# A change to a kernel

A Trainium2 kernel in Tile for eight cores. Each change is traced through the code before it is run; then its result is given, and at the end why.

## The inputs

From the reference program:

~~~python
D_MODEL = 4096
BATCH = 1
SEQ = 256
DEPTH = 1
HEAD_DIM = 128
N_HEADS = D_MODEL // HEAD_DIM
N_HEADS_A = N_HEADS // 2
N_HEADS_B = N_HEADS - N_HEADS_A
D_A = N_HEADS_A * HEAD_DIM
D_B = N_HEADS_B * HEAD_DIM
D_MIX = D_A + D_B
DILATED_PATTERNS = ((128, 1), (512, 4), (2048, 16))
Q_BLOCK = 128
NSA_KV_HEADS = 2
NSA_GROUP = N_HEADS_B // NSA_KV_HEADS
D_KV_B = NSA_KV_HEADS * HEAD_DIM
CMP_BLOCK = 32
CMP_STRIDE = 16
CMP_HIDDEN = 2 * HEAD_DIM
SLC_BLOCK = 64
SLC_TOP = 16
SLC_LOCAL = 2
WIN_B = 512
NORM_EPS = 1e-6
kernel_name = 'hybrid_dilated_nsa_block'
_drawn_inputs = setup_float32
def setup_float32(seed: int = 0) -> dict:
    key = jax.random.key(0)
    ks = jax.random.split(key, 14)
    d_in = sum(_in_widths())
    f = CMP_BLOCK * HEAD_DIM
    nrm = jax.random.normal
    return {
        'x': nrm(ks[0], (BATCH, SEQ, D_MODEL), jnp.float32),
        'norm_g': 1.0 + 0.02 * nrm(ks[1], (DEPTH, D_MODEL), jnp.float32),
        'w_in': nrm(ks[2], (DEPTH, D_MODEL, d_in), jnp.float32) * D_MODEL ** -0.5,
        'cmp_k_pe': 0.1 * nrm(ks[3], (DEPTH, CMP_BLOCK, HEAD_DIM), jnp.float32),
        'cmp_k_w1': nrm(ks[4], (DEPTH, f, CMP_HIDDEN), jnp.float32) * f ** -0.5,
        'cmp_k_w2': nrm(ks[5], (DEPTH, CMP_HIDDEN, HEAD_DIM), jnp.float32) * CMP_HIDDEN ** -0.5,
        'cmp_v_pe': 0.1 * nrm(ks[6], (DEPTH, CMP_BLOCK, HEAD_DIM), jnp.float32),
        'cmp_v_w1': nrm(ks[7], (DEPTH, f, CMP_HIDDEN), jnp.float32) * f ** -0.5,
        'cmp_v_w2': nrm(ks[8], (DEPTH, CMP_HIDDEN, HEAD_DIM), jnp.float32) * CMP_HIDDEN ** -0.5,
        'out_g_a': 1.0 + 0.02 * nrm(ks[9], (DEPTH, D_A), jnp.float32),
        'out_g_b': 1.0 + 0.02 * nrm(ks[10], (DEPTH, D_B), jnp.float32),
        'w_out': nrm(ks[11], (DEPTH, D_MIX, D_MODEL), jnp.float32) * D_MIX ** -0.5,
        'final_g': 1.0 + 0.02 * nrm(ks[12], (D_MODEL,), jnp.float32),
    }
def setup_float32(seed=0):
    import zlib
    import numpy as np
    out = dict(_drawn_inputs(seed))
    spreads = {}
    factors = {'norm_g': 3.205,
     'cmp_k_pe': 8.0,
     'out_g_a': 30.867,
     'out_g_b': 32.096,
     'final_g': 8.297,
     'cmp_v_pe': 5.465}
    for name, (base, spread) in spreads.items():
        noise = np.random.default_rng([zlib.crc32(name.encode()), seed]).standard_normal(out[name].shape)
        drawn = base * np.exp(spread * noise) if base else spread * noise
        out[name] = jnp.asarray(drawn.astype(out[name].dtype))
    for name, factor in factors.items():
        out[name] = (out[name] * factor).astype(out[name].dtype)
    return out
def setup_inputs():
    return {k: jnp.asarray(v).astype(jnp.bfloat16) for k, v in setup_float32(0).items()}
~~~

## The kernel

This version passes the check below. Parts that the changes do not touch are left out, as marked.

~~~python
import math
import numpy as np
import concourse.bass as bass
from concourse import mybir
from concourse.libnrt import PhysicalAddress, get_dma_mask_from_physical, logical_to_physical_core_id
F32 = mybir.dt.float32
BF16 = mybir.dt.bfloat16
ALU = mybir.AluOpType
ACT = mybir.ActivationFunctionType
AX = mybir.AxisListType
ET = mybir.EngineType
NEG = -1.0e30
EPS = 1e-6
QA, KA, VA, ZA, QB, KV, ZB, GB = 0, 2048, 4096, 6144, 8192, 10240, 11776, 13824
CORES = ("core_a", "core_b", "hbm")
def input_shard_spec():
    return {
        "x": (None, None, CORES),
        "norm_g": (None, CORES),
        "cmp_k_pe": (None, CORES, None),
        "cmp_k_w1": (None, CORES, None),
        "cmp_v_pe": (None, CORES, None),
        "cmp_v_w1": (None, CORES, None),
        "out_g_a": (None, CORES),
        "out_g_b": (None, CORES),
        "w_out": (None, None, CORES),
        "final_g": (CORES,),
    }
def _slopes():
    sl = (2.0 ** (-8.0 * np.arange(1, 17) / 16)).astype(np.float32).reshape(8, 1, 2)
    return np.ascontiguousarray(np.broadcast_to(sl, (8, 128, 2)))
def kernel(tc, ins, outs):
    nc = tc.nc
    x, w_in, w_out, out = ins["x"], ins["w_in"], ins["w_out"], outs[0]
    sl_np = _slopes()
    sl_d = nc.inline_tensor(sl_np, name="slope_const")
    pe_, dve, act, pool, sp = nc.tensor, nc.vector, nc.scalar, nc.gpsimd, nc.sync
    groups = [list(range(8))]
    with (
        tc.sbuf_pool(name="sb", bufs=1) as sb,
        tc.sbuf_pool(name="wp", bufs=33) as wp,
        tc.sbuf_pool(name="tmp", bufs=3) as tp,
        tc.psum_pool(name="ps", bufs=8) as pp,
        tc.manual_schedule(),
    ):
        def bank(dt=F32):
            t = pp.tile([128, 512 if dt == F32 else 1024], dt, name="bank", tag="bank")
            return t
        xn = sb.tile([128, 2, 512], BF16, name="xn")
        ng = sb.tile([128, 4], BF16, name="ng")
        x_s = [sb.tile([128, 130 if p == 3 else 128], F32, name=f"x_s{p}") for p in range(4)]
        x_all = [sb.tile([128, 8, 130 if p == 3 else 128], F32, name=f"x_all{p}") for p in range(4)]
        idf = sb.tile([128, 128], F32, name="idf")
        idb = sb.tile([128, 128], BF16, name="idb")
        onesb = sb.tile([128, 128], BF16, name="onesb")
        rows = sb.tile([128, 128], BF16, name="rows")
        hg = sb.tile([128, 4, 128], BF16, name="hg")
        pc = sb.tile([128, 4, 128], BF16, name="pc")
        cols = sb.tile([128, 12], F32, name="cols")
        mA = sb.tile([128, 384], F32, name="mA")
        mC = sb.tile([128, 2, 15], F32, name="mC")
        cend = sb.tile([128, 2, 15], F32, name="cend")
        rvis = sb.tile([128, 2], F32, name="rvis")
        slp = sb.tile([128, 2], F32, name="slp")
        jrow = sb.tile([128, 384], F32, name="jrow")
        mB = sb.tile([128, 384], F32, name="mB")
        biasA = sb.tile([128, 2, 384], F32, name="biasA")
        biasB = sb.tile([128, 2, 384], F32, name="biasB")
        biasC = sb.tile([128, 2, 30], F32, name="biasC")
        warm = sb.tile([128, 512], BF16, name="warm")
        rr = sb.tile([128, 2], F32, name="rr")
        mhalf = sb.tile([128, 2], F32, name="mhalf")
        R = sb.tile([128, 256], F32, name="R")
        gates = sb.tile([128, 2, 6], F32, name="gates")
        w1 = sb.tile([128, 2, 4, 256], BF16, name="w1")
        w2 = sb.tile([128, 2, 2, 128], BF16, name="w2")
        gfr = sb.tile([128, 512], BF16, name="gfr")
        gfin = sb.tile([128, 512], BF16, name="gfin")
        gin = sb.tile([128, 4, 48], BF16, name="gin")
        g_s = sb.tile([128, 8, 12], F32, name="g_s")
        g_all = sb.tile([128, 8, 12], F32, name="g_all")
        kv_s = sb.tile([128, 2, 192], BF16, name="kv_s")
        kv_all = sb.tile([128, 2, 1536], BF16, name="kv_all")
        kvg = sb.tile([128, 2, 4, 128], BF16, name="kvg")
        kwT = sb.tile([128, 2, 256], BF16, name="kwT")
        cT = sb.tile([128, 2, 2, 272], BF16, name="cT")
        rl = sb.tile([128, 2, 4, 30], BF16, name="rl")
        h_s = sb.tile([128, 120], F32, name="h_s")
        h_all = sb.tile([128, 8, 120], F32, name="h_all")
        kcmpT = sb.tile([128, 15], BF16, name="kcmpT")
        vcmp = sb.tile([128, 128], BF16, name="vcmp")
        qbT = sb.tile([128, 2, 256], BF16, name="qbT")
        qaT = sb.tile([128, 2, 256], BF16, name="qaT")
        kaT = sb.tile([128, 2, 256], BF16, name="kaT")
        va = sb.tile([128, 2, 256], BF16, name="va")
        I32 = mybir.dt.int32
        cntA, dist, dmod = biasA[:, 1, :], biasA[:, 0, :].bitcast(I32), biasB[:].bitcast(I32)
        oT = sb.tile([128, 2, 256], F32, name="oT")
        hitA = oT[:].rearrange("p a c -> p (a c)")[:, 0:384]
        y_s = [sb.tile([128, 130], F32, name=f"y_s{i}") for i in range(4)]
        y_all = [sb.tile([128, 8, 130], F32, name=f"y_all{i}") for i in range(4)]
        rab = sb.tile([128, 2, 2], F32, name="rab")
        tmpo = sb.tile([128, 2, 512], F32, name="tmpo")
        ss_s = [sb.tile([128, 2 + 3 * i], F32, name=f"ss_s{i}") for i in range(2)]
        ss_all = [sb.tile([128, 8, 2 + 3 * i], F32, name=f"ss_all{i}") for i in range(2)]
        u_all = [sb.tile([128, 8, 128], F32, name=f"u_all{i}") for i in range(4)]
        shared = [t[:] for t in x_all] + [kv_all[:], h_all[:], g_all[:]] + [t[:] for t in y_all] + [t[:] for t in u_all] + [t[:] for t in ss_all]
        with tc.collective(replica_groups=groups, shared_outs=shared, sems=16) as cc:
            dve.memset(warm[:], 0.0)
            dve.memset(rows[:], 0.0)
            pool.memset(idf[:], 1.0)
            pool.affine_select(out=idf[:], in_=idf[:], pattern=[[-1, 128]], compare_op=ALU.is_equal,
                               fill=0.0, base=0, channel_multiplier=1)
            pool.tensor_copy(idb[:], idf[:])
            def after(inst, first, reason):
                tc.add_manual_dep(
                    inst.ins, first.ins.name,
                    mybir.DependencyInfo(mybir.DependencyClass.Sync, mybir.DependencyReason.DATA),
                    reason=reason)
            last = []
            DEPTH = 4
            def dma(out_ap, in_ap, paced=True):
                d = sp.dma_start(out=out_ap, in_=in_ap)
                if paced:
                    if len(last) >= DEPTH:
                        after(d, last[-DEPTH], "pace")
                    last.append(d)
                return d
            def kslice(t, i):
                return t.rearrange("(r q p) c -> q p r c", q=4, p=128)[i // 2, :, 4 * (i % 2):4 * (i % 2) + 4, :]
            def wtile():
                return wp.tile([128, 4, 262], BF16, name="wc", tag="wc")
            def wload(c0, i):
                t = wtile()
                dma(t[:, :, 0:256], kslice(w_in[0, :, bass.ds(c0, 256)], i))
                return t
            apid = act.partition_id()
            sp.dma_start(out=xn[:, :, 0:128], in_=x[0, :, 0:128].rearrange("(t p) c -> p t c", p=128))
# ... lines 139 to 142 left out
            first = {ET.SP: sp.snap((8 - pid) >> 3)}
            vhalf = nc.s_assert_within(vpid >> 2, 0, 1, skip_runtime_bounds_check_because="core index is below 8")
            p512 = sp.snap(pid * 512)
            p256 = sp.snap(pid * 256)
# ... lines 147 to 158 left out
            def warmup(n):
                for _ in range(n):
                    pe_.matmul(wbank[:], warm[:, 0:128], warm[:], start=True, stop=True)
            warmup(4)
            def xpiece(p):
                tx = bank(BF16)
                for tt in range(2):
                    pe_.transpose(tx[:, tt * 128:(tt + 1) * 128], xn[:, tt, p * 128:(p + 1) * 128], idb[:])
                return dve.tensor_tensor(out=x_s[p][:, 0:128].bitcast(BF16), in0=tx[:, 0:256],
                                         in1=ng[:, p:p + 1].to_broadcast([128, 256]), op=ALU.mult)
            ev0 = xpiece(0)
# ... lines 170 to 173 left out
            for tt in range(2):
                junk = tp.tile([128, 512], BF16, name="junk", tag="junk")
                act.activation(out=junk[:], in_=xn[:, tt, :], func=ACT.Square,
                               accum_out=x_s[3][:, 128 + tt:129 + tt])
            due = {}
            def bcast(i, dst, src, pat, dep=None, more=False, kind="repeat"):
                inc = cc.remote_dma_broadcast_einops(dst, src, remote_sem=cc.sems[i], **{kind: pat})
                if dep is not None:
                    after(cc.last_trigger, dep, "order on the DMA engines")
                due.setdefault(i, []).append((inc, dst))
                if not more:
                    cc.wait_inc(cc.sems[i], sum(n for n, _ in due[i]), acquire=[d for _, d in due[i]])
            for i in range(8):
                for a, c0 in enumerate((p256 + VA, p256 + QB, p256 + KA, p256 + QA)):
                    if i or a > 0:
                        if i == 0 and a == 1:
                            dma(qb0[:, 2:4, 0:256], kslice(w_in[0, :, bass.ds(c0, 256)], 0)[:, 2:4, :])
                            after(last[-1], ev0, "after the first piece")
                            wA[a].append(qb0)
                        else:
                            wA[a].append(wload(c0, i))
                        if i == 4 and a == 1:
                            dma(slp[:], sl_d[bass.ds(pid, 1), :, :].rearrange("o p c -> p (o c)"), False)
                        if i == 3 and a == 2:
                            dma(gin[:], w_in[0, bass.ds(p512, 512), GB:GB + 48].rearrange("(q p) c -> p q c", p=128), False)
            def consts_0():
                pool.memset(onesb[:], 1.0)
                pool.memset(mhalf[:], -0.5)
                pool.memset(hg[:], 0.0)
                pool.memset(gfr[:], 0.0)
                pool.memset(pc[:], 0.0)
                pool.iota(jrow[:, 0:128], pattern=[[1, 128]], base=0, channel_multiplier=0,
                          allow_small_or_imprecise_dtypes=True)
                pool.iota(jrow[:, 128:384], pattern=[[1, 256]], base=0, channel_multiplier=0,
                          allow_small_or_imprecise_dtypes=True)
                pool.memset(mB[:], 0.0)
                pool.affine_select(out=mB[:, 0:128], in_=mB[:, 0:128], pattern=[[-1, 128]],
                                   compare_op=ALU.is_ge, fill=NEG, base=0, channel_multiplier=1)
                pool.affine_select(out=mB[:, 128:384], in_=mB[:, 128:384], pattern=[[-1, 256]],
                                   compare_op=ALU.is_ge, fill=NEG, base=128, channel_multiplier=1)
                pool.iota(dist[:, 0:128], pattern=[[-1, 128]], base=1024, channel_multiplier=1)
                pool.iota(dist[:, 128:384], pattern=[[-1, 256]], base=1024 + 128, channel_multiplier=1)
                pool.iota(cend[:], pattern=[[0, 2], [16, 15]], base=31, channel_multiplier=0,
                          allow_small_or_imprecise_dtypes=True)
                pool.memset(mC[:], 0.0)
                pool.affine_select(out=mC[:], in_=mC[:], pattern=[[128, 2], [-16, 15]], compare_op=ALU.is_ge, fill=NEG,
                                   base=-31, channel_multiplier=1)
                pool.memset(rvis[:], 1.0)
                pool.affine_select(out=rvis[:], in_=rvis[:], pattern=[[128, 2]], compare_op=ALU.is_ge, fill=0.0,
                                   base=-31, channel_multiplier=1)
            def xcast(p):
                bcast(p, x_all[p][:], x_s[p][:], "R p c -> S p R c", last_x[(0, 4, 11, 18)[p]] if p else None, more=(p == 3))
            last_x = list(last)
            xcast(0)
# ... lines 228 to 241 left out
            for n in range(16):
# ... lines 243 to 248 left out
                if n == 3:
                    dma(gfr[0:128:32, :], ins["final_g"][:].partition_broadcast(4))
            def xk(kt, lo=0, n=256):
                return x_all[kt // 8][:, kt % 8, lo // 2:(lo + n) // 2].bitcast(BF16)
            vap, qbp, kap, qap = ([bank(), bank()] for _ in range(4))
            def rms_scale(dst, src, n):
                dve.tensor_scalar(out=dst, in0=src, scalar1=1.0 / n, scalar2=EPS, op0=ALU.mult, op1=ALU.add)
                pool.tensor_tensor(out=dst, in0=dst, in1=mhalf[:, 0:dst.shape[1]], op=ALU.pow)
            diag = sb.tile([128, 2, 2, 128], BF16, name="diag")
            rhl = sb.tile([128, 2, 2], F32, name="rhl")
            rhb = sb.tile([128, 2], BF16, name="rhb")
            SC = 128.0 ** -0.5
            for i in range(8):
# ... lines 262 to 265 left out
                if i == 1:
                    dve.tensor_scalar(out=cntA, in0=dist, scalar1=1024.0 + 128.0, scalar2=None, op0=ALU.is_le)
                    for n, m in enumerate((3, 15)):
                        dve.tensor_scalar(out=dmod[:, n, :], in0=dist, scalar1=m, scalar2=None, op0=ALU.bitwise_and)
                        dve.tensor_scalar(out=hitA, in0=dmod[:, n, :], scalar1=0.0, scalar2=None, op0=ALU.is_equal)
                        dve.tensor_tensor(out=cntA, in0=cntA, in1=hitA, op=ALU.add)
                    dve.tensor_scalar(out=mA[:], in0=cntA, scalar1=0.5, scalar2=NEG, op0=ALU.is_lt, op1=ALU.mult)
                    dve.tensor_tensor(out=mA[:], in0=mA[:], in1=mB[:], op=ALU.add)
                    for edge, step in ((1.5, math.log(2.0)), (2.5, math.log(1.5))):
                        dve.tensor_scalar(out=hitA, in0=cntA, scalar1=edge, scalar2=step, op0=ALU.is_gt, op1=ALU.mult)
# ... lines 276 to 333 left out
            def kv_k(i):
                for tt in range(2) if i == 0 else ():
                    kvp.append(bank())
                for kt in range(4 * i, 4 * i + 4):
                    for tt in range(2):
                        pe_.matmul(kvp[tt][:, 0:198], xk(kt, tt * 128, 128), seqs["kv"][i][:, kt % 4, 64:262],
                                   start=(kt == 0), stop=(kt == 31))
            def z_k(nm, box, *chunks):
                for i in chunks:
                    for h in range(2) if i == 0 else ():
                        box[h] = bank()
                    for kt in range(4 * i, 4 * i + 4):
                        for h in range(2):
                            pe_.matmul(box[h][:, 0:256], seqs[nm][i][:, kt % 4, h * 128:(h + 1) * 128],
                                       xk(kt), start=(kt == 0), stop=(kt == 31))
            def s_stage(qT, kT):
                ps = bank()
                pe_.matmul(ps[:, 0:128], qT[:, 0:128], kT[:, 0:128], start=True, stop=True)
                pe_.matmul(ps[:, 128:384], qT[:, 128:256], kT, start=True, stop=True)
                return ps
            def m_stage(ps, bias):
                m = tp.tile([128, 8], F32, name="mm", tag="mm", bufs=7)
                e = tp.tile([128, 384], BF16, name="ee", tag="ee", bufs=6)
                for i, (lo, hi) in enumerate(((0, 128), (128, 384))):
                    t = tp.tile([128, 256], F32, name="sc", tag="sc", bufs=4)
                    dve.tensor_tensor_reduce(out=t[:, 0:hi - lo], in0=ps[:, lo:hi], in1=bias[:, lo:hi], scale=-1.0,
                                             scalar=3.0e38, op0=ALU.add, op1=ALU.min, accum_out=m[:, i:i + 1])
                    act.activation(out=e[:, lo:hi], in_=t[:, 0:hi - lo], func=ACT.Exp, bias=m[:, i:i + 1], scale=-1.0,
                                   accum_out=m[:, 2 + i:3 + i])
                return e, m
            def g_stage(em, gate):
                e, m = em
                p = tp.tile([128, 384], BF16, name="pt", tag="pt", bufs=6)
                dve.reciprocal(out=m[:, 4:6], in_=m[:, 2:4])
                for i, (lo, hi) in enumerate(((0, 128), (128, 384))):
                    if gate is None:
                        dve.tensor_scalar(out=p[:, lo:hi], in0=e[:, lo:hi], scalar1=m[:, 4 + i:5 + i], scalar2=None,
                                          op0=ALU.mult)
                    else:
                        dve.tensor_scalar(out=p[:, lo:hi], in0=e[:, lo:hi], scalar1=m[:, 4 + i:5 + i], scalar2=gate(i),
                                          op0=ALU.mult, op1=ALU.mult)
                return p
            def t_stage(p):
                t = bank(BF16)
                for i in range(3):
                    dst = (0, 1, 2)[i]
                    pe_.transpose(t[:, dst * 128:(dst + 1) * 128], p[:, i * 128:(i + 1) * 128], idb[:])
                pT = tp.tile([128, 384], BF16, name="pT", tag="pT", bufs=6)
                act.activation(out=pT[:], in_=t[:, 0:384], func=ACT.Copy)
                return pT
            def pv_stage(po, pT, v0, v1, first, lastp):
                pe_.matmul(po[:, 0:256], v0, pT[:, 0:256], start=first, stop=False, skip_group_check=True)
                pe_.matmul(po[:, 128:256], v1, pT[:, 256:384], start=False, stop=lastp, skip_group_check=True)
            zab, zbb = {}, {}
            gr = sb.tile([128, 2, 6], F32, name="gr")
            def finish_o(idx, po):
                if idx < 2:
                    dve.tensor_copy(oT[:, idx, :], po[:, 0:256])
                sq = tp.tile([128, 256], BF16, name="sq", tag="sq", bufs=2)
                act.activation(out=sq[:], in_=po[:, 0:256], func=ACT.Square)
                return sq
            def ss_stage(idx, sq):
                s = bank()
                for tt in range(2):
                    pe_.matmul(s[:, tt:tt + 1], sq[:, tt * 128:(tt + 1) * 128], onesb[:, 0:1], start=True, stop=True)
                dve.tensor_copy(y_s[idx][:, 128:130], s[:, 0:2])
            def z_act(box, h):
                zs = tp.tile([128, 256], F32, name="zs", tag="zs", bufs=2)
                dve.tensor_tensor(out=zs[:], in0=box[h][:, 0:256], in1=R[:], op=ALU.mult)
                th = tp.tile([128, 256], F32, name="th", tag="th", bufs=2)
                act.activation(out=th[:], in_=zs[:], func=ACT.Tanh, scale=0.5)
                return zs, th
            def z_out(idx, zt, o, eng):
                zs, th = zt
                y, gcol = y_s[idx][:, 0:128].bitcast(BF16), cols[:, idx:idx + 1]
                if eng is dve:
                    dve.scalar_tensor_tensor(out=th[:], in0=th[:], scalar=1.0, in1=zs[:], op0=ALU.add, op1=ALU.mult)
                    dve.scalar_tensor_tensor(out=y, in0=o, scalar=gcol, in1=th[:], op0=ALU.mult, op1=ALU.mult)
                else:
                    eng.tensor_scalar(out=th[:], in0=th[:], scalar1=1.0, scalar2=gcol, op0=ALU.add, op1=ALU.mult)
                    eng.tensor_tensor(out=th[:], in0=th[:], in1=zs[:], op=ALU.mult)
                    eng.tensor_tensor(out=y, in0=th[:], in1=o, op=ALU.mult)
                bcast((6, 15, 7, 8)[idx], y_all[idx][:], y_s[idx][:], "R p c -> S p R c")
            def pv_b(psT, pwT, pcT):
                po = bank()
                pv_stage(po, psT, kvg[:, 0, 1, :], kvg[:, 1, 1, :], True, False)
                pv_stage(po, pwT, kvg[:, 0, 3, :], kvg[:, 1, 3, :], False, False)
                pe_.matmul(po[:, 0:256], vcmp[:], pcT, start=False, stop=True, skip_group_check=True)
                return po
            def c_stage():
# ... lines 424 to 428 left out
                t = sb.tile([128, 4, 15], F32, name="tc")
                mc = sb.tile([128, 3, 4], F32, name="mc")
                ec = sb.tile([128, 4, 15], F32, name="ec")
                dve.tensor_tensor(out=t[:].rearrange("p a c -> p (a c)"), in0=ps[:, 0:60],
                                  in1=biasC[:].rearrange("p h c -> p (h c)"), op=ALU.add)
                dve.tensor_reduce(out=mc[:, 0, :], in_=t[:], axis=AX.X, op=ALU.max)
                dve.tensor_tensor(out=t[:], in0=t[:], in1=mc[:, 0, :].unsqueeze(2).to_broadcast([128, 4, 15]),
                                  op=ALU.subtract)
                act.activation(out=ec[:], in_=t[:], func=ACT.Exp)
                dve.tensor_reduce(out=mc[:, 1, :], in_=ec[:], axis=AX.X, op=ALU.add)
                dve.reciprocal(out=mc[:, 2, :], in_=mc[:, 1, :])
                dve.tensor_tensor(out=mc[:, 2, :].rearrange("p (h t) -> p h t", h=2),
                                  in0=mc[:, 2, :].rearrange("p (h t) -> p h t", h=2),
                                  in1=gates[:].rearrange("p t (h b) -> p h t b", h=2)[:, :, :, 0], op=ALU.mult)
                dve.tensor_tensor(out=pc[:, :, 0:15], in0=ec[:], in1=mc[:, 2, :].unsqueeze(2).to_broadcast([128, 4, 15]),
                                  op=ALU.mult)
                return pc
            def ct_stage(pc):
                t = bank(BF16)
                for i in range(4):
                    pe_.transpose(t[:, i * 128:(i + 1) * 128], pc[:, i, :], idb[:])
                pcT = sb.tile([128, 512], BF16, name="pcT")
                act.activation(out=pcT[:], in_=t[:, 0:512], func=ACT.Copy)
                return pcT
            gate = lambda h, b: (lambda tt: gates[:, tt, h * 3 + b:h * 3 + b + 1])
            kv_k(0)
# ... lines 455 to 460 left out
            ea1 = m_stage(sa1, biasA[:, 1])
            pa0 = g_stage(ea0, None)
            for i in range(4, 8):
                kv_k(i)
            pa1 = g_stage(ea1, None)
            for tt in range(2):
                act.activation(out=kv_s[:, tt, :], in_=kvp[tt][:, 0:192], func=ACT.Copy, scale=rr[:, tt:tt + 1])
                dve.tensor_scalar(out=gr[:, tt, :], in0=kvp[tt][:, 192:198], scalar1=rr[:, tt:tt + 1],
                                  scalar2=None, op0=ALU.mult)
            bcast(4, kv_all[:].rearrange("p a (r c) -> p a r c", r=8), kv_s[:], "R p a c -> S p a R c")
            act.activation(out=gates[:], in_=gr[:], func=ACT.Tanh, scale=0.5)
            dve.tensor_scalar(out=gates[:], in0=gates[:], scalar1=0.5, scalar2=0.5, op0=ALU.mult, op1=ALU.add)
            g0v = gates[:].rearrange("p t (h b) -> p t h b", h=2)[:, :, :, 0]
            dve.tensor_tensor(out=g0v, in0=g0v, in1=rvis[:].unsqueeze(2).to_broadcast([128, 2, 2]), op=ALU.mult)
# ... lines 475 to 478 left out
            po = bank()
            pv_stage(po, pa0T, va[:, 0, 0:128], va[:, 1, 0:128], True, True)
            sqa0 = finish_o(0, po)
            z_k("za", zab, 2)
            po = bank()
            pv_stage(po, pa1T, va[:, 0, 128:256], va[:, 1, 128:256], True, True)
            sqa1 = finish_o(1, po)
            z_k("za", zab, 3)
# ... lines 487 to 491 left out
            for a, c in ((0, 0), (1, 2)):
                for tt in range(2):
                    pe_.transpose(tk2[:, a * 256 + tt * 128:a * 256 + (tt + 1) * 128], kvg[:, tt, c, :], idb[:])
            act.activation(out=kwT[:].rearrange("p a t -> p (a t)"), in_=tk2[:, 0:512], func=ACT.Copy)
            tkv = [bank(BF16), bank(BF16)]
            for kvi in range(2):
# ... lines 498 to 502 left out
            dve.tensor_copy(cT[:, 0, :, 0:256], tkv[0][:, 0:512].rearrange("p (g t) -> p g t", g=2))
            act.activation(out=cT[:, 1, :, 0:256], in_=tkv[1][:, 0:512].rearrange("p (g t) -> p g t", g=2), func=ACT.Copy)
            vl = dve.snap(vpid * 4)
            for kvi in range(2):
                dve.tensor_tensor(out=rl[:, kvi].rearrange("p i (g c) -> p g i c", g=2),
                                  in0=cT[:, kvi, :, bass.ds(vl, 240)].rearrange("p g (c s) -> p g s c", s=16)[:, :, 0:4, :],
                                  in1=cols[:, 4 + kvi * 4:8 + kvi * 4].unsqueeze(1).unsqueeze(3).to_broadcast([128, 2, 4, 15]),
                                  op=ALU.add)
            z_k("za", zab, 4)
            ss0 = s_stage(qbT[:, 0, :], kwT[:, 0, :])
            es0 = m_stage(ss0, biasB[:, 0])
            hp = bank()
            for kvi in range(2):
                for half in range(2):
                    o0 = (kvi * 2 + half) * 30
                    for i in range(4):
                        pe_.matmul(hp[:, o0:o0 + 30], w1[:, kvi, i, half::2], rl[:, kvi, i, :],
                                   start=(i == 0), stop=(i == 3))
            dve.tensor_copy(h_s[:], hp[:, 0:120])
# ... lines 522 to 532 left out
            hh = sb.tile([128, 4, 15], F32, name="hh")
            vg15 = dve.snap(vhalf * 15)
            dve.tensor_reduce(out=hh[:], in_=h_all[:].rearrange("p r (a c) -> p a c r", a=4)[:, :, bass.ds(vg15, 15), :],
                              axis=AX.X, op=ALU.add)
            h2 = sb.tile([128, 4, 15], F32, name="h2")
            dve.tensor_tensor(out=h2[:], in0=hh[:], in1=hh[:], op=ALU.mult)
            dve.tensor_scalar(out=h2[:], in0=h2[:], scalar1=0.044715, scalar2=1.0, op0=ALU.mult, op1=ALU.add)
            dve.tensor_tensor(out=h2[:], in0=h2[:], in1=hh[:], op=ALU.mult)
            act.activation(out=h2[:], in_=h2[:], func=ACT.Tanh, scale=0.7978845608028654)
            ps0 = g_stage(es0, gate(0, 1))
            dve.scalar_tensor_tensor(out=hg[:, :, 0:15], in0=h2[:], scalar=1.0, in1=hh[:], op0=ALU.add, op1=ALU.mult)
            pw0 = g_stage(ew0, gate(0, 2))
            zt0 = z_act(zab, 0)
            zt1 = z_act(zab, 1)
            z_out(0, zt0, oT[:, 0, :], pool)
            z_out(1, zt1, oT[:, 1, :], pool)
            z_k("zb", zbb, 0)
            z_k("zb", zbb, 1)
            cp = bank()
            for half in range(2):
                pe_.matmul(cp[:, 0:15], w2[:, 0, half, :], hg[:, half, 0:15], start=(half == 0), stop=(half == 1))
            for half in range(2):
                pe_.matmul(cp[:, 128:256], hg[:, 2 + half, :], w2[:, 1, half, :], start=(half == 0), stop=(half == 1))
            dve.tensor_scalar(out=kcmpT[:], in0=cp[:, 0:15], scalar1=0.5, scalar2=None, op0=ALU.mult)
            dve.tensor_scalar(out=vcmp[:], in0=cp[:, 128:256], scalar1=0.5, scalar2=None, op0=ALU.mult)
            ps1 = g_stage(es1, gate(1, 1))
            pw1 = g_stage(ew1, gate(1, 2))
# ... lines 560 to 575 left out
            ss_stage(2, sqb0)
            ss_stage(3, sqb1)
            zt2 = z_act(zbb, 0)
            zt3 = z_act(zbb, 1)
            z_out(2, zt2, pb0[:, 0:256], dve)
            z_out(3, zt3, pb1[:, 0:256], dve)
            def branch_scale(br):
                s4 = tp.tile([128, 2, 2], F32, name="s4", tag="s4", bufs=2)
                for h in range(2):
                    v = y_all[br * 2 + h][:, :, 128:130]
                    dve.tensor_reduce(out=s4[:, h, :], in_=v.rearrange("p r t -> p t r"), axis=AX.X, op=ALU.add)
                dve.tensor_tensor(out=rab[:, br, :], in0=s4[:, 0, :], in1=s4[:, 1, :], op=ALU.add)
                rms_scale(rab[:, br, :], rab[:, br, :], 2048.0)
            def oproj(br, outs_, hs=(0, 1), rs=range(8)):
                for h in hs:
                    for r in rs:
                        n = (br * 2 + h) * 8 + r
                        wt = wo[n // 2][:].rearrange("p a b -> p (a b)")[:, (n % 2) * 512:(n % 2) * 512 + 512]
                        for tt, dst, lo, hi in outs_:
                            pe_.matmul(dst[:, 0:hi - lo], y_all[br * 2 + h][:, r, tt * 64:(tt + 1) * 64].bitcast(BF16),
                                       wt[:, lo:hi], start=(h == 0 and r == 0), stop=(h == 1 and r == 7))
            cuts = ((0, 0, 256), (0, 256, 512), (1, 0, 256), (1, 256, 416), (1, 416, 512))
            ssc = (0, 1, 0, 1, 2)
            psem = (10, 11, 13, 13, 14)
            def cut_of(i, r):
                tt, lo, hi = cuts[i]
                lo0 = lo // 256 * 256
                return u_all[2 * tt + lo // 256][:, r, (lo - lo0) // 2:(hi - lo0) // 2]
            def to_rank0(tt, before, later):
                ss_inc = None
                for arm in tc.SwitchCoreId([ET.Pool]):
                    rank = arm.logical % 8
                    root = PhysicalAddress.from_phys(
                        logical_to_physical_core_id(arm.logical - rank, arm.node_id_4), node_id=arm.node_id_4)
                    def piece(i):
                        cc.remote_dma(cut_of(i, rank), cut_of(i, 0), remote_sem=cc.sems[psem[i]], pid=root.pnc,
                                      routing_id=root.rid,
                                      dma_engine_mask=get_dma_mask_from_physical(arm.pa.phys, root.phys))
                    for i in before if rank else ():
                        piece(i)
                    ss_inc = cc.remote_dma_broadcast_einops(ss_all[tt][:], ss_s[tt][:], remote_sem=cc.sems[9 + 3 * tt],
                                                            repeat="R p c -> S p R c")
                    if rank:
                        piece(later)
                    else:
                        inc = 0
                        for k in range(1, 8):
                            peer = logical_to_physical_core_id(arm.logical + k, arm.node_id_4)
                            inc += bin(get_dma_mask_from_physical(peer, root.phys)).count("1")
                        cc.wait_inc(cc.sems[psem[before[0]]], inc * len(before),
                                    acquire=[cut_of(i, slice(1, 8)) for i in before])
                        cc.wait_inc(cc.sems[psem[later]], inc, acquire=[cut_of(later, slice(1, 8))])
                cc.wait_inc(cc.sems[9 + 3 * tt], ss_inc, acquire=[ss_all[tt][:]])
            us = {}
            u4 = sb.tile([128, 96], F32, name="u4")
            a2r = mB[:, 0:96]
            def mix(i):
                tt, lo, hi = cuts[i]
                n = hi - lo
                u = us[i] = u4 if i == 4 else tp.tile([128, 512], F32, name="u", tag="u", bufs=2)
                dve.scalar_tensor_tensor(out=u[:, 0:n], in0=accb[i][:, 0:n], scalar=rab[:, 1, tt:tt + 1],
                                         in1=tmpo[:, tt, lo:hi], op0=ALU.mult, op1=ALU.add)
            def square(i):
                tt, lo, hi = cuts[i]
                n = hi - lo
                junk = tp.tile([128, 512], BF16, name="junk", tag="junk")
                act.activation(out=junk[:, 0:n], in_=us[i][:, 0:n], func=ACT.Square, accum_out=ss_s[tt][:, ssc[i]:ssc[i] + 1])
            def square_known(i):
                tt, lo, hi = cuts[i]
                junk = tp.tile([128, 512], BF16, name="junk", tag="junk")
                act.activation(out=junk[:, 0:hi - lo], in_=tmpo[:, tt, lo:hi], func=ACT.Square, accum_out=ss_s[tt][:, 2:3])
                dve.tensor_scalar(out=a2r, in0=tmpo[:, tt, lo:hi], scalar1=rab[:, 1, tt:tt + 1], scalar2=None,
                                  op0=ALU.mult)
            def square_late(i):
                tt, lo, hi = cuts[i]
                n = hi - lo
                junk = tp.tile([128, 512], BF16, name="junk", tag="junk")
                junk2 = tp.tile([128, 512], BF16, name="junk", tag="junk")
                act.activation(out=junk[:, 0:n], in_=accb[i][:, 0:n], func=ACT.Square, scale=rab[:, 1, tt:tt + 1],
                               accum_out=ss_s[tt][:, 3:4])
                dve.scalar_tensor_tensor(out=junk2[:, 0:n], in0=accb[i][:, 0:n], scalar=2.0, in1=a2r,
                                         op0=ALU.mult, op1=ALU.mult, accum_out=ss_s[tt][:, 4:5])
            def gain(i, eng=dve):
                tt, lo, hi = cuts[i]
                eng.tensor_tensor(out=cut_of(i, 0).bitcast(BF16), in0=us[i][:, 0:hi - lo],
                                  in1=gfin[:, lo:hi], op=ALU.mult)
            def tail1(i):
                mix(i)
                square(i)
                gain(i)
            epst = sb.tile([128, 1], F32, name="epst")
            rt = sb.tile([128, 2, 4], F32, name="rt")
            def root(tt):
                dve.tensor_reduce(out=rt[:, tt, 1:2], in_=ss_all[tt][:], axis=AX.XY, op=ALU.add)
                act.activation(out=rt[:, tt, 2:3], in_=rt[:, tt, 1:2], func=ACT.Sqrt, scale=1.0 / 4096.0, bias=epst[:])
            def recip(tt):
                dve.reciprocal(out=rt[:, tt, 3:4], in_=rt[:, tt, 2:3])
            def put(tt, half, r0, n, eng=dve):
                v = u_all[2 * tt + half][:, r0:r0 + n, :].bitcast(BF16)
                if eng is act:
                    act.activation(out=v, in_=v, func=ACT.Copy, scale=rt[:, tt, 3:4])
                else:
                    eng.tensor_scalar(out=v, in0=v, scalar1=rt[:, tt, 3:4], scalar2=None, op0=ALU.mult)
            def store(tt, half, r0, n):
                v = u_all[2 * tt + half][:, r0:r0 + n, :].bitcast(BF16)
                stores.append((out[0, tt * 128:(tt + 1) * 128, :].rearrange("p (r c) -> p r c", r=8)
                               [:, r0:r0 + n, half * 256:half * 256 + 256], v))
            stores = []
            acca = [bank(), bank()]
            accb = [bank() for _ in range(5)]
            def part(i, hs=(0, 1)):
                tt, lo, hi = cuts[i]
                oproj(1, ((tt, accb[i], lo, hi),), hs)
            def plus_x(tt):
                dve.scalar_tensor_tensor(out=tmpo[:, tt, :], in0=acca[tt][:], scalar=rab[:, 0, tt:tt + 1],
                                         in1=xn[:, tt, :], op0=ALU.mult, op1=ALU.add)
            a_both = ((0, acca[0], 0, 512), (1, acca[1], 0, 512))
            oproj(0, a_both, (0,))
            oproj(0, a_both, (1,), range(6))
            oproj(0, a_both[:1], (1,), range(6, 8))
            dve.stream_shuffle(gfin[:], gfr[:], [0] * 32)
            branch_scale(0)
            dve.memset(epst[:], EPS)
            act.activation(out=rt[:, 0, 0:1], in_=epst[:], func=ACT.Sqrt)
            branch_scale(1)
            plus_x(0)
            part(0, (0,))
            part(1, (0,))
            part(0, (1,))
            tail1(0)
            part(1, (1,))
            tail1(1)
            to_rank0(0, (0,), 1)
            oproj(0, a_both[1:], (1,), range(6, 8))
            plus_x(1)
            square_known(4)
            root(0)
            part(2)
            recip(0)
            put(0, 0, 4, 4)
            put(0, 0, 0, 4, act)
            put(0, 1, 1, 1, pool)
            mix(2)
            square(2)
            put(0, 1, 0, 1, act)
            gain(2)
            part(3)
            mix(3)
            square(3)
            gain(3)
            part(4)
            square_late(4)
            put(0, 1, 4, 4)
            put(0, 1, 2, 2, act)
            mix(4)
            gain(4)
            to_rank0(1, (2, 3), 4)
            root(1)
            recip(1)
            put(1, 0, 6, 2)
            put(1, 0, 2, 4)
            put(1, 0, 0, 2, act)
            put(1, 1, 4, 4)
            put(1, 1, 0, 4)
            for piece in ((0, 0, 4, 4), (0, 0, 0, 4), (0, 1, 4, 4), (0, 1, 0, 4),
                          (1, 0, 6, 2), (1, 0, 2, 4), (1, 0, 0, 2), (1, 1, 4, 4), (1, 1, 0, 4)):
                store(*piece)
            for arm in tc.Switch(first, 2):
                if arm == 1:
                    for dst, src in stores:
                        sp.dma_start(out=dst, in_=src)
~~~

## The check

Each version is built for the chip and then run in the instruction-level simulator with its race detector on. The run must end, and the outputs must be finite and agree with the reference within bounds. A version can fail by a data race, a semaphore race, a deadlock, NaN or inf, wrong values, a read of memory that it has not written, or a refusal by the build. The simulator fills memory that was never written with NaN and refuses most reads of bytes that still belong to an earlier tile. Tile gives a tile its slot at its first write; tiles of one tag take their slots in the order in which the code first writes them, while other ready work may be reordered; a deadlock over slots is found when the kernel is built.

## Change 1, to the kernel above

~~~diff
--- before.py
+++ after.py
@@ -101,8 +101,8 @@
         y_all = [sb.tile([128, 8, 130], F32, name=f"y_all{i}") for i in range(4)]
         rab = sb.tile([128, 2, 2], F32, name="rab")
         tmpo = sb.tile([128, 2, 512], F32, name="tmpo")
-        ss_s = [sb.tile([128, 2 + 3 * i], F32, name=f"ss_s{i}") for i in range(2)]
-        ss_all = [sb.tile([128, 8, 2 + 3 * i], F32, name=f"ss_all{i}") for i in range(2)]
+        ss_s = [sb.tile([128, 2 + i], F32, name=f"ss_s{i}") for i in range(2)]
+        ss_all = [sb.tile([128, 8, 2 + i], F32, name=f"ss_all{i}") for i in range(2)]
         u_all = [sb.tile([128, 8, 128], F32, name=f"u_all{i}") for i in range(4)]
         shared = [t[:] for t in x_all] + [kv_all[:], h_all[:], g_all[:]] + [t[:] for t in y_all] + [t[:] for t in u_all] + [t[:] for t in ss_all]
         with tc.collective(replica_groups=groups, shared_outs=shared, sems=16) as cc:
@@ -594,13 +594,12 @@
                         for tt, dst, lo, hi in outs_:
                             pe_.matmul(dst[:, 0:hi - lo], y_all[br * 2 + h][:, r, tt * 64:(tt + 1) * 64].bitcast(BF16),
                                        wt[:, lo:hi], start=(h == 0 and r == 0), stop=(h == 1 and r == 7))
-            cuts = ((0, 0, 256), (0, 256, 512), (1, 0, 256), (1, 256, 416), (1, 416, 512))
+            cuts = ((0, 0, 256), (0, 256, 512), (1, 0, 256), (1, 256, 448), (1, 448, 512))
             ssc = (0, 1, 0, 1, 2)
-            psem = (10, 11, 13, 13, 14)
+            moved = ((0, 0, 256), (0, 256, 512), (1, 0, 256), (1, 256, 512))
+            psem = (10, 11, 13, 14)
             def cut_of(i, r):
-                tt, lo, hi = cuts[i]
-                lo0 = lo // 256 * 256
-                return u_all[2 * tt + lo // 256][:, r, (lo - lo0) // 2:(hi - lo0) // 2]
+                return u_all[i][:, r, :]
             def to_rank0(tt, before, later):
                 ss_inc = None
                 for arm in tc.SwitchCoreId([ET.Pool]):
@@ -611,8 +610,8 @@
                         cc.remote_dma(cut_of(i, rank), cut_of(i, 0), remote_sem=cc.sems[psem[i]], pid=root.pnc,
                                       routing_id=root.rid,
                                       dma_engine_mask=get_dma_mask_from_physical(arm.pa.phys, root.phys))
-                    for i in before if rank else ():
-                        piece(i)
+                    if rank:
+                        piece(before)
                     ss_inc = cc.remote_dma_broadcast_einops(ss_all[tt][:], ss_s[tt][:], remote_sem=cc.sems[9 + 3 * tt],
                                                             repeat="R p c -> S p R c")
                     if rank:
@@ -622,60 +621,50 @@
                         for k in range(1, 8):
                             peer = logical_to_physical_core_id(arm.logical + k, arm.node_id_4)
                             inc += bin(get_dma_mask_from_physical(peer, root.phys)).count("1")
-                        cc.wait_inc(cc.sems[psem[before[0]]], inc * len(before),
-                                    acquire=[cut_of(i, slice(1, 8)) for i in before])
-                        cc.wait_inc(cc.sems[psem[later]], inc, acquire=[cut_of(later, slice(1, 8))])
+                        for i in (before, later):
+                            cc.wait_inc(cc.sems[psem[i]], inc, acquire=[cut_of(i, slice(1, 8))])
                 cc.wait_inc(cc.sems[9 + 3 * tt], ss_inc, acquire=[ss_all[tt][:]])
             us = {}
-            u4 = sb.tile([128, 96], F32, name="u4")
-            a2r = mB[:, 0:96]
             def mix(i):
                 tt, lo, hi = cuts[i]
                 n = hi - lo
-                u = us[i] = u4 if i == 4 else tp.tile([128, 512], F32, name="u", tag="u", bufs=2)
-                dve.scalar_tensor_tensor(out=u[:, 0:n], in0=accb[i][:, 0:n], scalar=rab[:, 1, tt:tt + 1],
+                if tt not in us:
+                    us[tt] = tp.tile([128, 512], F32, name="u", tag="u", bufs=2)
+                dve.scalar_tensor_tensor(out=us[tt][:, lo:hi], in0=accb[i][:, 0:n], scalar=rab[:, 1, tt:tt + 1],
                                          in1=tmpo[:, tt, lo:hi], op0=ALU.mult, op1=ALU.add)
             def square(i):
                 tt, lo, hi = cuts[i]
                 n = hi - lo
                 junk = tp.tile([128, 512], BF16, name="junk", tag="junk")
-                act.activation(out=junk[:, 0:n], in_=us[i][:, 0:n], func=ACT.Square, accum_out=ss_s[tt][:, ssc[i]:ssc[i] + 1])
-            def square_known(i):
-                tt, lo, hi = cuts[i]
-                junk = tp.tile([128, 512], BF16, name="junk", tag="junk")
-                act.activation(out=junk[:, 0:hi - lo], in_=tmpo[:, tt, lo:hi], func=ACT.Square, accum_out=ss_s[tt][:, 2:3])
-                dve.tensor_scalar(out=a2r, in0=tmpo[:, tt, lo:hi], scalar1=rab[:, 1, tt:tt + 1], scalar2=None,
-                                  op0=ALU.mult)
-            def square_late(i):
+                act.activation(out=junk[:, 0:n], in_=us[tt][:, lo:hi], func=ACT.Square, accum_out=ss_s[tt][:, ssc[i]:ssc[i] + 1])
+            def square_dve(i):
                 tt, lo, hi = cuts[i]
                 n = hi - lo
                 junk = tp.tile([128, 512], BF16, name="junk", tag="junk")
-                junk2 = tp.tile([128, 512], BF16, name="junk", tag="junk")
-                act.activation(out=junk[:, 0:n], in_=accb[i][:, 0:n], func=ACT.Square, scale=rab[:, 1, tt:tt + 1],
-                               accum_out=ss_s[tt][:, 3:4])
-                dve.scalar_tensor_tensor(out=junk2[:, 0:n], in0=accb[i][:, 0:n], scalar=2.0, in1=a2r,
-                                         op0=ALU.mult, op1=ALU.mult, accum_out=ss_s[tt][:, 4:5])
+                dve.tensor_tensor_reduce(out=junk[:, 0:n], in0=us[tt][:, lo:hi], in1=us[tt][:, lo:hi], scale=1.0, scalar=0.0,
+                                         op0=ALU.mult, op1=ALU.add, accum_out=ss_s[tt][:, ssc[i]:ssc[i] + 1])
             def gain(i, eng=dve):
-                tt, lo, hi = cuts[i]
-                eng.tensor_tensor(out=cut_of(i, 0).bitcast(BF16), in0=us[i][:, 0:hi - lo],
+                tt, lo, hi = moved[i]
+                eng.tensor_tensor(out=cut_of(i, 0).bitcast(BF16), in0=us[tt][:, lo:hi],
                                   in1=gfin[:, lo:hi], op=ALU.mult)
             def tail1(i):
                 mix(i)
                 square(i)
                 gain(i)
             epst = sb.tile([128, 1], F32, name="epst")
+            seen = sb.tile([128, 8], F32, name="seen")
             rt = sb.tile([128, 2, 4], F32, name="rt")
             def root(tt):
                 dve.tensor_reduce(out=rt[:, tt, 1:2], in_=ss_all[tt][:], axis=AX.XY, op=ALU.add)
                 act.activation(out=rt[:, tt, 2:3], in_=rt[:, tt, 1:2], func=ACT.Sqrt, scale=1.0 / 4096.0, bias=epst[:])
             def recip(tt):
                 dve.reciprocal(out=rt[:, tt, 3:4], in_=rt[:, tt, 2:3])
-            def put(tt, half, r0, n, eng=dve):
+            def put(tt, half, r0, n, on_act=False):
                 v = u_all[2 * tt + half][:, r0:r0 + n, :].bitcast(BF16)
-                if eng is act:
+                if on_act:
                     act.activation(out=v, in_=v, func=ACT.Copy, scale=rt[:, tt, 3:4])
                 else:
-                    eng.tensor_scalar(out=v, in0=v, scalar1=rt[:, tt, 3:4], scalar2=None, op0=ALU.mult)
+                    dve.tensor_scalar(out=v, in0=v, scalar1=rt[:, tt, 3:4], scalar2=None, op0=ALU.mult)
             def store(tt, half, r0, n):
                 v = u_all[2 * tt + half][:, r0:r0 + n, :].bitcast(BF16)
                 stores.append((out[0, tt * 128:(tt + 1) * 128, :].rearrange("p (r c) -> p r c", r=8)
@@ -705,39 +694,38 @@
             tail1(0)
             part(1, (1,))
             tail1(1)
-            to_rank0(0, (0,), 1)
+            to_rank0(0, 0, 1)
             oproj(0, a_both[1:], (1,), range(6, 8))
             plus_x(1)
-            square_known(4)
             root(0)
             part(2)
             recip(0)
             put(0, 0, 4, 4)
-            put(0, 0, 0, 4, act)
-            put(0, 1, 1, 1, pool)
+            put(0, 0, 0, 4, on_act=True)
             mix(2)
             square(2)
-            put(0, 1, 0, 1, act)
+            put(0, 1, 0, 2, on_act=True)
             gain(2)
             part(3)
             mix(3)
             square(3)
+            part(4)
+            mix(4)
+            square_dve(4)
             gain(3)
-            part(4)
-            square_late(4)
+            to_rank0(1, 2, 3)
+            put(0, 1, 2, 2, on_act=True)
             put(0, 1, 4, 4)
-            put(0, 1, 2, 2, act)
-            mix(4)
-            gain(4)
-            to_rank0(1, (2, 3), 4)
             root(1)
+            dve.tensor_copy(seen[:, 0:7], u_all[2][:, 1:8, 0])
+            act.copy(seen[:, 7:8], u_all[2][:, 1:2, 0])
             recip(1)
             put(1, 0, 6, 2)
             put(1, 0, 2, 4)
-            put(1, 0, 0, 2, act)
+            put(1, 0, 0, 2, on_act=True)
             put(1, 1, 4, 4)
             put(1, 1, 0, 4)
-            for piece in ((0, 0, 4, 4), (0, 0, 0, 4), (0, 1, 4, 4), (0, 1, 0, 4),
+            for piece in ((0, 0, 4, 4), (0, 0, 0, 4), (0, 1, 0, 4), (0, 1, 4, 4),
                           (1, 0, 6, 2), (1, 0, 2, 4), (1, 0, 0, 2), (1, 1, 4, 4), (1, 1, 0, 4)):
                 store(*piece)
             for arm in tc.Switch(first, 2):
~~~

### Trace

1. Hunks in order.
   - `ss_s`/`ss_all` for tt=1 shrink from 5 columns to 3; tt=0 stays at 2.
   - `cuts` 3 and 4 become (1,256,448) and (1,448,512). `moved` has four entries, `psem` becomes (10,11,13,14), and `cut_of(i, r)` is all of `u_all[i][:, r, :]`.
   - `to_rank0` takes a single `before`, with one wait per piece.
   - `u4`, `a2r`, `square_known` and `square_late` go. `us` is keyed by tt, and `square_dve` is new.
   - `gain` uses `moved`; `seen` [128,8] is new; `put` loses its Pool form.
   - The tail is reordered, with two small reads into `seen` and two stores swapped.

2. Statistics columns. `ssc = (0, 1, 0, 1, 2)`: cuts 0 and 1 write columns 0,1 of `ss_s[0]`, width 2. Cuts 2, 3 and 4 write columns 0,1,2 of `ss_s[1]`, width 3. Does the broadcast send an unwritten column? `square(2)`, `square(3)` and `square_dve(4)` all stand before `to_rank0(1, 2, 3)`, so all three are filled. `root` sums XY over [8,3]: 24 partial sums covering 0:256, 256:448 and 448:512, the whole 512-column share of each core. The divisor 4096 is 8×512, so the mean is right.

3. Cuts against banks. `part(3)` writes `accb[3][:, 0:192]`, rhs `wt[:, 256:448]`; `part(4)` writes `accb[4][:, 0:64]`, rhs `wt[:, 448:512]`. Each fits one 2 KiB bank. Each accumulator has its own tile, with start at h=0,r=0 and stop at h=1,r=7. `acca` 2 plus `accb` 5 is still 7 tiles of the tag. A start clears only its own bank's bits (PSUM page of the Trainium skill), so part(4) cannot clear part(3)'s.

4. `us` by tt. `mix(0)` makes `us[0]` and writes 0:256; `mix(1)` finds key 0 and writes 256:512. `mix(2)` makes `us[1]`, writing 0:256; `mix(3)` writes 256:448 and `mix(4)` writes 448:512. Can a gain read unwritten columns? `gain(2)` reads 0:256 after `mix(2)`. `gain(3)` reads 256:512 and stands after `mix(4)` on DVE, with Tile supplying the wait. Two tiles under `bufs=2` means neither waits for a slot. All four sums read their own written ranges.

5. `square_dve`. The form is out bf16 [128,64], both inputs fp32 SBUF, `op0=mult`, `op1=add`, `scale=1.0`, `scalar=0.0`, accumulator an fp32 column. In `m_stage` the same builder call takes scale −1 and seed 3.0e38 with min, so scale multiplies the elementwise result and scalar seeds the reduction. Here that gives 0 plus the sum of u². Would bf16 output be refused as low-precision accumulation? The accumulator destination is `ss_s`, fp32; only the discarded `junk` is bf16. Both inputs are the same AP, so they start in one quadrant.

6. Shapes moved. `gain(i)` writes `u_all[i][:, 0, :].bitcast(BF16)`: 128 fp32 words become 256 bf16. `moved[i]` spans 256 columns in every entry, and `gfin[:, lo:hi]` matches. `u_all[2*tt+half]` in `put` and `store` uses the same numbering: i=2 is tt 1, half 0; i=3 is tt 1, half 1.

7. Semaphores. On root the first call waits sem 10 for `inc` and sem 11 for `inc`; the second call waits 13 and 14. Each of seven peers sends one piece per semaphore, and `inc` sums the seven mask popcounts. Can one wait be met by another piece's increments? Previously pieces 2 and 3 shared 13 with `inc * len(before)`; now each piece has its own. Printed broadcasts with literal indices use 4, 6, 15, 7 and 8, and `xcast` passes its loop index p, over four x tiles; statistics use 9 and 12, and 12 = 9+3·1. None is 13 or 14. Some broadcast lines are left out, but 14 was already a piece semaphore.

8. Circular waits. A peer's Pool issues piece 2, the statistics broadcast, piece 3, then waits on sem 12. Root's Pool issues its broadcast first, then waits 13, 14, 12. No send depends on something that follows a root wait: piece 3 needs only `gain(3)`, and the broadcast needs `square(3)` and `square_dve(4)`. DVE then runs `put(0,1,4,4)`, needing only first-call data, and blocks in `root(1)` until sem 12. ACT's `put(0,1,2,2)` needs `rt[:,0,3:4]` from `recip(0)`, issued long before. Hence no cycle across cores.

9. Source overwrite. A peer sends from `u_all[i][:, 0, :]`, and `put` later scales row 0 in place. Does the send still read? The DMA's source is a declared operand of `remote_dma` in Pool's arm, so Tile's write-after-read tracking covers `put(0,1,0,2)` and `put(1,0,0,2)`. The DMA page of the Trainium skill makes the completion semaphore the ordering, and Tile generates that wait. The old code's row-0 put followed the first call likewise.

10. Put coverage. `u_all[0]`: 4–7, 0–3. `u_all[1]`: ACT 0–1, ACT 2–3, DVE 4–7. `u_all[2]`: 6–7, 2–5, 0–1. `u_all[3]`: 4–7, 0–3. Each row is scaled once; the removed Pool row 1 is in ACT's 0–1. The swapped stores name the same ranges.

11. `seen`. DVE copies `u_all[2][:, 1:8, 0]`, shape [128,7], into `seen[:, 0:7]`; ACT copies row 1 into `seen[:, 7:8]`. Who wrote the source on root? The peers, acquired by `cut_of(2, slice(1, 8))` before the sem 12 wait. On a peer, rows 1–7 have no printed writer, yet `put(1, 0, ...)` there reads exactly those bytes in both versions; the copies add no new byte. An fp32 view of two finite bf16 is finite, and nobody reads `seen`. Do the later in-place writes race with the copy? ACT's `put(1,0,0,2)` overwrites row 1, which DVE's copy read: a tracked cross-engine hazard, and DVE's copy waits for nothing from that put. DVE's rows 2–7 follow in its own queue, under Tile's ordering. The two `seen` ranges are disjoint.

12. Removed names: `u4`, `a2r`, `square_known` and `square_late` have no remaining callers, and `put(..., pool)` is gone; `on_act` is used throughout. SBUF use falls.

13. Weighing. The riskiest new accesses are the `seen` reads of remotely written rows, closed by the acquire of `cut_of(i, slice(1, 8))` on sem 13, followed in Pool order by the sem 12 wait that `root(1)` needs. Residual doubt lies in the builder's treatment of `tensor_tensor_reduce` with add, and in the peers' unwritten rows. A pass is the forecast.

Verdict before the run: it passes the check (chance of passing: 83 in 100).

### Result

The version passed the check.

## Why change 1 passed

A near version read memory that it had not written, or went out of bounds:

~~~text
concourse.bass_interp.WorkerFailure: Worker process crashed during simulation: 2 (exit code 1), 3 (exit code 1), 4 (exit code 1), 5 (exit code 1), 6 (exit code 1), 7 (exit code 1), 8 (exit code 1)
Worker 2 raised RuntimeError: Attempt to read data for sbuf tensor ss_s1_173 (id: 71) accessed memory that's partially uninitialized
(The other workers' errors are in this exception's `raised`, and on stderr.)
~~~

From that version to this one (the hunks that bear on the fault; 4 others are left out):

~~~diff
--- before.py
+++ after.py
@@ -102,6 +102,6 @@
         rab = sb.tile([128, 2, 2], F32, name="rab")
         tmpo = sb.tile([128, 2, 512], F32, name="tmpo")
-        ss_s = [sb.tile([128, 2 + 3 * i], F32, name=f"ss_s{i}") for i in range(2)]
-        ss_all = [sb.tile([128, 8, 2 + 3 * i], F32, name=f"ss_all{i}") for i in range(2)]
+        ss_s = [sb.tile([128, 2 + i], F32, name=f"ss_s{i}") for i in range(2)]
+        ss_all = [sb.tile([128, 8, 2 + i], F32, name=f"ss_all{i}") for i in range(2)]
         u_all = [sb.tile([128, 8, 128], F32, name=f"u_all{i}") for i in range(4)]
         shared = [t[:] for t in x_all] + [kv_all[:], h_all[:], g_all[:]] + [t[:] for t in y_all] + [t[:] for t in u_all] + [t[:] for t in ss_all]
@@ -623,17 +622,14 @@
                             peer = logical_to_physical_core_id(arm.logical + k, arm.node_id_4)
                             inc += bin(get_dma_mask_from_physical(peer, root.phys)).count("1")
-                        cc.wait_inc(cc.sems[psem[before[0]]], inc * len(before),
-                                    acquire=[cut_of(i, slice(1, 8)) for i in before])
-                        cc.wait_inc(cc.sems[psem[later]], inc, acquire=[cut_of(later, slice(1, 8))])
+                        for i in (before, later):
+                            cc.wait_inc(cc.sems[psem[i]], inc, acquire=[cut_of(i, slice(1, 8))])
                 cc.wait_inc(cc.sems[9 + 3 * tt], ss_inc, acquire=[ss_all[tt][:]])
             us = {}
-            u4 = sb.tile([128, 96], F32, name="u4")
-            a2r = mB[:, 0:96]
-            r2t = sb.tile([128, 1], F32, name="r2t")
             def mix(i):
                 tt, lo, hi = cuts[i]
                 n = hi - lo
-                u = us[i] = u4 if i == 4 else tp.tile([128, 512], F32, name="u", tag="u", bufs=2)
-                dve.scalar_tensor_tensor(out=u[:, 0:n], in0=accb[i][:, 0:n], scalar=rab[:, 1, tt:tt + 1],
+                if tt not in us:
+                    us[tt] = tp.tile([128, 512], F32, name="u", tag="u", bufs=2)
+                dve.scalar_tensor_tensor(out=us[tt][:, lo:hi], in0=accb[i][:, 0:n], scalar=rab[:, 1, tt:tt + 1],
                                          in1=tmpo[:, tt, lo:hi], op0=ALU.mult, op1=ALU.add)
             def square(i):
@@ -641,23 +637,14 @@
                 n = hi - lo
                 junk = tp.tile([128, 512], BF16, name="junk", tag="junk")
-                act.activation(out=junk[:, 0:n], in_=us[i][:, 0:n], func=ACT.Square, accum_out=ss_s[tt][:, ssc[i]:ssc[i] + 1])
-            def square_known(i):
-                tt, lo, hi = cuts[i]
-                junk = tp.tile([128, 512], BF16, name="junk", tag="junk")
-                act.activation(out=junk[:, 0:hi - lo], in_=tmpo[:, tt, lo:hi], func=ACT.Square, accum_out=ss_s[tt][:, 2:3])
-                dve.tensor_scalar(out=a2r, in0=tmpo[:, tt, lo:hi], scalar1=rab[:, 1, tt:tt + 1], scalar2=None,
-                                  op0=ALU.mult)
-            def square_late(i):
+                act.activation(out=junk[:, 0:n], in_=us[tt][:, lo:hi], func=ACT.Square, accum_out=ss_s[tt][:, ssc[i]:ssc[i] + 1])
+            def square_dve(i):
                 tt, lo, hi = cuts[i]
                 n = hi - lo
                 junk = tp.tile([128, 512], BF16, name="junk", tag="junk")
-                junk2 = tp.tile([128, 512], BF16, name="junk", tag="junk")
-                act.activation(out=junk[:, 0:n], in_=accb[i][:, 0:n], func=ACT.Square, scale=rab[:, 1, tt:tt + 1],
-                               accum_out=r2t[:])
-                dve.scalar_tensor_tensor(out=junk2[:, 0:n], in0=accb[i][:, 0:n], scalar=2.0, in1=a2r,
-                                         op0=ALU.mult, op1=ALU.mult, accum_out=ss_s[tt][:, 4:5])
+                dve.tensor_tensor_reduce(out=junk[:, 0:n], in0=us[tt][:, lo:hi], in1=us[tt][:, lo:hi], scale=1.0, scalar=0.0,
+                                         op0=ALU.mult, op1=ALU.add, accum_out=ss_s[tt][:, ssc[i]:ssc[i] + 1])
             def gain(i, eng=dve):
-                tt, lo, hi = cuts[i]
-                eng.tensor_tensor(out=cut_of(i, 0).bitcast(BF16), in0=us[i][:, 0:hi - lo],
+                tt, lo, hi = moved[i]
+                eng.tensor_tensor(out=cut_of(i, 0).bitcast(BF16), in0=us[tt][:, lo:hi],
                                   in1=gfin[:, lo:hi], op=ALU.mult)
             def tail1(i):
@@ -707,37 +695,36 @@
             part(1, (1,))
             tail1(1)
-            to_rank0(0, (0,), 1)
+            to_rank0(0, 0, 1)
             oproj(0, a_both[1:], (1,), range(6, 8))
             plus_x(1)
-            square_known(4)
             root(0)
             part(2)
             recip(0)
             put(0, 0, 4, 4)
-            put(0, 0, 0, 4, act)
-            put(0, 1, 1, 1, pool)
+            put(0, 0, 0, 4, on_act=True)
             mix(2)
             square(2)
-            put(0, 1, 0, 1, act)
+            put(0, 1, 0, 2, on_act=True)
             gain(2)
             part(3)
             mix(3)
             square(3)
+            part(4)
+            mix(4)
+            square_dve(4)
             gain(3)
-            part(4)
-            square_late(4)
+            to_rank0(1, 2, 3)
+            put(0, 1, 2, 2, on_act=True)
             put(0, 1, 4, 4)
-            put(0, 1, 2, 2, act)
-            mix(4)
-            gain(4)
-            to_rank0(1, (2, 3), 4)
             root(1)
+            dve.tensor_copy(seen[:, 0:7], u_all[2][:, 1:8, 0])
+            act.copy(seen[:, 7:8], u_all[2][:, 1:2, 0])
             recip(1)
             put(1, 0, 6, 2)
             put(1, 0, 2, 4)
-            put(1, 0, 0, 2, act)
+            put(1, 0, 0, 2, on_act=True)
             put(1, 1, 4, 4)
             put(1, 1, 0, 4)
-            for piece in ((0, 0, 4, 4), (0, 0, 0, 4), (0, 1, 4, 4), (0, 1, 0, 4),
+            for piece in ((0, 0, 4, 4), (0, 0, 0, 4), (0, 1, 0, 4), (0, 1, 4, 4),
                           (1, 0, 6, 2), (1, 0, 2, 4), (1, 0, 0, 2), (1, 1, 4, 4), (1, 1, 0, 4)):
                 store(*piece)
~~~

The place most likely to break is the statistics broadcast in `to_rank0(1, 2, 3)`: it sends `ss_s[tt][:]`, every column of `ss_s[1]`, so each column needs a writer on the same core.

Here the tile is `[128, 2 + i]`, three columns for i=1. `ssc = (0, 1, 0, 1, 2)` sends `square(2)` to column 0, `square(3)` to column 1 and `square_dve(4)` to column 2. All three calls stand before the send, and each accumulates into `ss_s[tt][:, ssc[i]:ssc[i] + 1]`.

The near version keeps `2 + 3 * i`, five columns. Two `square` calls fill 0 and 1, `square_known` fills 2 and `square_late` fills 4. Its ScalarE square goes to `accum_out=r2t[:]`, so column 3 has no writer. The message names `ss_s1` as "partially uninitialized", which fits one missing column out of five; the message does not name the reading instruction, and the broadcast is the only printed read of that tile. The rule, a refused read of unwritten bytes, comes from the message and the check.

The `seen` reads hold on the root through `acquire=[cut_of(i, slice(1, 8))]`: `wait_inc` stops no engine, but this core's later reads of those rows wait for the count.

On a chip. No chip run of this version is shown, and a pass in the simulator leaves that open.

The trace in hindsight. The forecast was right, and step 2 decided it: it checked that columns 0, 1 and 2 are all filled before the send.

Step 8 is false in "then waits on sem 12" and "then waits 13, 14, 12": with the default arguments Pool executes no such wait; later accesses to the acquired buffers wait. Its absence of a cycle still holds, since sends are not held by those declarations.

Step 13 is false in "followed in Pool order by the sem 12 wait": the acquire on sem 13 alone orders the `seen` reads.

Step 4 miscounts in "All four sums": there are five, one for each cut, and each does read a written range.

Step 7 rested partly on left-out broadcast lines, and step 9 on Tile's tracking of a remote send's source. The pass settles, for the simulator, the `tensor_tensor_reduce` form and the peers' reads of rows 1 to 7.

To carry over. When a change alters the width of a tile that is broadcast whole, or redirects an `accum_out`, list the writer of every column before the send.
